# A change to a kernel

A Trainium2 kernel in raw Bass. Each change is traced through the code before it is run; then its result is given, and at the end why.

## The inputs

From the reference program:

~~~python
D_MODEL = 1024
BATCH = 1
SEQ = 512
DEPTH = 2
DEC_BATCH = 8
DEC_SEQ = 16
PAST_LEN = 256
CHUNK = 64
HEAD_DIM = 64
N_MLSTM_HEADS = 4
N_ATT_HEADS = 8
N_POOL_GROUPS = 4
POOL_GROUP_DIM = 64
POOL_WINDOWS = (2, 4, 8, 16)
POOL_HIST = 15
D_MLSTM = N_MLSTM_HEADS * HEAD_DIM
D_ATT = N_ATT_HEADS * HEAD_DIM
D_POOL = N_POOL_GROUPS * POOL_GROUP_DIM
D_MIX = D_MLSTM + D_ATT + D_POOL
N_IDX_HEADS = 4
D_IDX = 64
TOPK_MAX = 256
IDX_QBLK = 32
N_BUCKETS = 32
MAX_DISTANCE = 128
D_FF = 2816
N_EXPERTS = 8
TOP_K = 2
D_FF_EXPERT = 1408
N_DENSE = (DEPTH + 1) // 2
N_MOE = DEPTH // 2
D_IN = 4 * D_MLSTM + 2 * N_MLSTM_HEADS + 3 * D_ATT + N_IDX_HEADS * D_IDX + D_IDX + N_IDX_HEADS + D_POOL
FORGET_BIAS = 3.0
EPS = 1e-6
kernel_name = 'hybrid_streaming_mlstm_dsa_pool_step'
_drawn_inputs = setup_inputs
def setup_inputs(seed: int = 0) -> dict:
    key = jax.random.key(seed)
    keys = list(jax.random.split(key, 40))
    counter = [0]
    def nrm(shape, scale=1.0):
        k = keys[counter[0]]
        counter[0] += 1
        return jax.random.normal(k, shape, jnp.float32) * scale
    D = D_MODEL
    inputs = {
        'x_prompt': nrm((BATCH, SEQ, D)),
        'x_sample': nrm((DEC_BATCH, DEC_SEQ, D)),
        'c_prompt': nrm((BATCH, D)),
        'c_sample': nrm((DEC_BATCH, D)),
        'cache_k': nrm((DEPTH, DEC_BATCH, PAST_LEN, N_ATT_HEADS, HEAD_DIM)),
        'cache_v': nrm((DEPTH, DEC_BATCH, PAST_LEN, N_ATT_HEADS, HEAD_DIM)),
        'cache_kidx': nrm((DEPTH, DEC_BATCH, PAST_LEN, D_IDX)),
        'state_C': nrm((DEPTH, DEC_BATCH, N_MLSTM_HEADS, HEAD_DIM, HEAD_DIM), 0.5),
        'state_n': nrm((DEPTH, DEC_BATCH, N_MLSTM_HEADS, HEAD_DIM)),
        'state_m': nrm((DEPTH, DEC_BATCH, N_MLSTM_HEADS)),
        'state_pool': nrm((DEPTH, DEC_BATCH, POOL_HIST, D_POOL)),
        'rel_bias': nrm((N_BUCKETS, N_ATT_HEADS), 0.5),
        'norm_g': 1.0 + nrm((DEPTH, 2, D), 0.02),
        'w_ada': nrm((DEPTH, D, 6 * D), 0.5 * D ** -0.5),
        'b_ada': nrm((DEPTH, 6 * D), 0.02),
        'w_in': nrm((DEPTH, D, D_IN), D ** -0.5),
        'b_gates': jnp.concatenate([nrm((DEPTH, N_MLSTM_HEADS), 0.1),
                                    FORGET_BIAS + nrm((DEPTH, N_MLSTM_HEADS), 0.1)], axis=-1),
        'w_pool': nrm((DEPTH, N_POOL_GROUPS, POOL_GROUP_DIM, POOL_GROUP_DIM), POOL_GROUP_DIM ** -0.5),
        'pool_scale': 1.0 + nrm((DEPTH, D_POOL), 0.02),
        'w_out': nrm((DEPTH, D_MIX, D), D_MIX ** -0.5),
        'w1': nrm((N_DENSE, D, D_FF), D ** -0.5),
        'w3': nrm((N_DENSE, D, D_FF), D ** -0.5),
        'w2': nrm((N_DENSE, D_FF, D), D_FF ** -0.5),
        'w_router': nrm((N_MOE, D, N_EXPERTS), D ** -0.5),
        'b_router': nrm((N_MOE, N_EXPERTS), 0.01),
        'we1': nrm((N_MOE, N_EXPERTS, D, D_FF_EXPERT), D ** -0.5),
        'we3': nrm((N_MOE, N_EXPERTS, D, D_FF_EXPERT), D ** -0.5),
        'we2': nrm((N_MOE, N_EXPERTS, D_FF_EXPERT, D), D_FF_EXPERT ** -0.5),
        'final_g': 1.0 + nrm((D,), 0.02),
    }
    return inputs
def setup_inputs(seed=0):
    import zlib
    import numpy as np
    out = dict(_drawn_inputs(seed))
    spreads = {}
    factors = {'pool_scale': 4.941, 'b_router': 5.067, 'final_g': 2.933}
    for name, (base, spread) in spreads.items():
        noise = np.random.default_rng([zlib.crc32(name.encode()), seed]).standard_normal(out[name].shape)
        drawn = base * np.exp(spread * noise) if base else spread * noise
        out[name] = __import__('jax').numpy.asarray(drawn.astype(out[name].dtype))
    for name, factor in factors.items():
        out[name] = (out[name] * factor).astype(out[name].dtype)
    return out
~~~

## The kernel

This version passes the check below. Parts that the changes do not touch are left out, as marked.

~~~python
import math
from contextlib import ExitStack
import numpy as np
import concourse.bass as bass
from concourse import mybir
P = 128
D = 1024
KD = D // P
TP = 512
NB, TS = 8, 16
T = TP + NB * TS
NT = T // P
NTP = TP // P
DEPTH = 2
PAST = 256
NH, HD = 8, 64
# ... lines 17 to 20 left out
KEYS_S = PAST + TS
SEL_P = min(256, TP // 4)
SEL_S = min(256, KEYS_S // 4)
# ... lines 24 to 29 stand in the diff
MARK = -3e38
SCALE = HD ** -0.5
NBUK = 32
NREL = 640
# ... lines 34 to 36 left out
NSLOT = 4
SLOT = 2816
Z_CHUNKS = ["mq", "mk", "mo", "mv", "iq", "ik", "aq0", "aq1", "ak0", "ak1", "av0", "av1", "pu"]
OUT_CHUNKS = 4
W2_CHUNKS = [2, 2, 2, 1, 1]
EXPERT_CHUNKS = NF + len(W2_CHUNKS)
# ... lines 43 to 50 left out
def shape_constants():
# ... lines 52 to 56 left out
    c["causal"] = np.stack([caus, np.where(own, caus, NEG)], 1).astype(np.float32)
    c["batch_of"] = (p[:, None] // TS == np.arange(NB)).astype(np.float32)
    c["batch_row"] = np.broadcast_to((p[None, :] // TS == np.arange(NB)[:, None]).reshape(1, -1),
# ... lines 60 to 66 stand in the diff
    c["restart"] = np.broadcast_to(rst, (MH, PADS)).copy()
    rel = np.arange(NREL) - (TP - 1)
    half, exact = NBUK // 2, NBUK // 4
    n = np.abs(rel)
# ... lines 71 to 85 left out
class Tally:
    def __init__(self):
        self.count, self.step, self.i, self.start = {}, {}, None, {}
    def add(self, name, n=1):
        self.count[name] = self.count.get(name, 0) + n
# ... lines 91 to 93 left out
        if self.i is None or name not in self.step:
            return c
        return self.i * self.step[name] + (c - self.first * self.step[name])
    def enter(self, i, steps, first=0):
        self.i, self.step, self.first = i, steps, first
        self.start = dict(self.count)
    def leave(self, trips):
        for name, c in self.count.items():
            used = c - self.start.get(name, 0)
            assert used == self.step.get(name, 0), (name, used, self.step.get(name))
            self.count[name] = c + used * (trips - 1)
        self.i = None
def z_units():
    out, b = [], 0
    for q, chunk in enumerate(Z_CHUNKS):
# ... lines 109 to 116 left out
            b += 2
        if chunk == "ik":
            for t in range(NT):
# ... lines 120 to 126 stand in the diff
    AX = mybir.AxisListType.X
    ctx = ExitStack()
    with ctx:
        def sb(name, shape):
            return ctx.enter_context(nc.sbuf_tensor(name, shape, F32))
        def sem(name):
            return ctx.enter_context(nc.semaphore(name))
        def along(ap, axis, n):
            u = ap.unsqueeze(axis)
            s = list(u.shape)
            s[axis] = n
            return u.broadcast_to(s)
        XT = sb("residual_t", [P, KD, T])
        HT = sb("hidden_t", [P, KD, T])
        MIX = sb("mix_t", [P, KD, T])
        WR = sb("weight_ring", [P, NSLOT, SLOT])
        MOD = sb("modulation_t", [P, DEPTH, 6 * KD, 1 + NB])
        VEC = sb("vectors_t", [P, 2 * P])
        ident = sb("ident", [P, P])
        ones = sb("ones", [P, P])
# ... lines 147 to 157 left out
        REG = sb("region", [P, 16400])
        TMP = sb("scratch", [P, 4750])
        V_ADA, V_NORM, V_FIN, V_POOL = 0, DEPTH * 6 * KD, P, P + KD
        def carver(t):
            at = [0]
            def carve(*shape, parts=P):
                n = int(np.prod(shape))
                v = t[0:parts, at[0]:at[0] + n]
                at[0] += n
                assert at[0] <= t.shape[1], at[0]
                names = "abcd"[:len(shape)]
                if len(shape) > 1:
                    v = v.rearrange(f"p ({' '.join(names)}) -> p {' '.join(names)}",
                                    **{k: s for k, s in zip(names[1:], shape[1:])})
                return v
            return carve
# ... lines 174 to 178 left out
        MQ, MK = r(2, T), r(2, T)
        IQ, IK = r(2, T), r(T)
        AV = r(NT, NH * HD)
        MVA = r(NT, MH, HD + 1)
        MO = r(NT, MH * HD)
# ... lines 184 to 190 stand in the diff
        CT9 = r(KD, 1 + NB)
        restart = carver(MIX[:, 0:2, :].rearrange("p k t -> p (k t)"))(PADS, parts=MH)
        batch_row = carver(SEL[:, :])(NB, P)
        h = carver(HTf)
# ... lines 195 to 227 left out
        KOUT, KIO, PUO = h(2, NH * HD), h(NT, HD), h(2, 2 * P)
        g = carver(TMP)
        RS, NT2, NTS = g(T), g(2, T), g(P)
# ... lines 231 to 239 stand in the diff
        stage_done = sem("stage_done")
        act_link, dve_link = sem("act_link"), sem("dve_link")
        weights_in = [sem(f"weights_in{s}") for s in range(NSLOT)]
        weights_used = sem("weights_used")
        x_in, consts_in, bias_out, bias_in = sem("x_in"), sem("consts_in"), sem("bias_out"), sem("bias_in")
        silu_c_ready, bias_row_ready = sem("silu_c_ready"), sem("bias_row_ready")
        squares_ready, root_ready = sem("squares_ready"), sem("root_ready")
        scaled_ready, modulated = sem("scaled_ready"), sem("modulated")
        state_in, state_out = sem("state_in"), sem("state_out")
        forget_abs_ready, softplus_ready = sem("forget_abs_ready"), sem("softplus_ready")
        exponents_ready, gates_ready, decay_rows_ready = sem("exponents_ready"), sem("gates_ready"), sem("decay_rows_ready")
        tokens_ready = sem("tokens_ready")
        masked_q_ready = sem("masked_q_ready")
        intra_logs_ready = sem("intra_logs_ready")
        max_rows_ready, decays_log_ready, decays_ready = sem("max_rows_ready"), sem("decays_log_ready"), sem("decays_ready")
        pool_rows_ready = sem("pool_rows_ready")
        intra_ready, key_weights_ready, h_ready, state_ready = sem("intra_ready"), sem("key_weights_ready"), sem("h_ready"), sem("state_ready")
        kidx_in, kidx_t_ready = sem("kidx_in"), sem("kidx_t_ready")
        relu_ready, relu_used = sem("relu_ready"), sem("relu_used")
        bias_head_in = [sem("bias_head_in0"), sem("bias_head_in1")]
        bias_head_used = sem("bias_head_used")
        logits_ready, exp_ready, probs_ready, pv_done = sem("logits_ready"), sem("exp_ready"), sem("probs_ready"), sem("pv_done")
        q_blocks_ready = sem("q_blocks_ready")
        kv_in = [sem("kv_in0"), sem("kv_in1")]
        kv_t_done, k_t_ready = sem("kv_t_done"), sem("k_t_ready")
# ... lines 265 to 272 stand in the diff
        UNITS = z_units()
        STATE_INS = 16 * 6
        STATE_OUTS = 2 * 16 * 3
        tiles = lambda t: slice(t * P, (t + 1) * P)
        SAMPLE = slice(TP, T)
# ... lines 278 to 282 left out
        ctx.enter_context(nc.allow_non_contiguous_dma(reason="a few rows of gate biases and states"))
        block = ctx.enter_context(nc.Block())
        @block.sync
        def _(sp):
            n = Tally()
            slots = Tally()
            def chunk(parts):
                q = slots.count.get("q", 0)
                slots.count["q"] = q + 1
                before = n.add("weights_used") - NSLOT
                if q >= NSLOT:
                    sp.wait_ge(weights_used, before)
                for dst, src in parts(WR[:, q % NSLOT, :]):
                    sp.dma_start(dst, src).then_inc(weights_in[q % NSLOT], 16)
            def rows(w):
                return w.rearrange("(k p) n -> p k n", p=P)
            def cols(w, spans):
                total = sum(s[1] for s in spans)
                def parts(slot):
# ... lines 302 to 308 left out
            sp.dma_start(XIN[:, 0:NTP, :], a["x_prompt"].rearrange("a (t p) d -> p (a t) d", p=P)).then_inc(x_in, 16)
            sp.dma_start(XIN[:, NTP, :], a["x_sample"].rearrange("b t d -> (b t) d")).then_inc(x_in, 16)
            for l in range(DEPTH):
                w = a["w_ada"][l, :, :].rearrange("(k p) (m n) -> m p k n", p=P, n=D)
                first = 0
                if l == 0:
                    first = 1
                    for part in range(4):
                        chunk(cols(w[0, :, :, :], [(256 * part, 256)]))
                with sp.Fori(first, 6) as i:
                    n.enter(i, {"weights_used": 4}, first)
                    q0 = slots.count.get("q", 0)
# ... lines 321 to 325 left out
            for l in range(DEPTH):
# ... lines 327 to 332 left out
                             "ik": [(C_IK, HD), (C_IK, HD), (C_MI, 8), (C_IW, 4)]}[name]
                    chunk(cols(w, spans))
# ... lines 335 to 341 stand in the diff
                    if l % 2 == 0:
                        w1, w3 = (a[x][l // 2, :, :].rearrange("(k p) (e n) -> e p k n", p=P, e=2) for x in ("w1", "w3"))
                        w2 = a["w2"][l // 2, :, :].rearrange("(e k p) n -> e p k n", p=P, e=2)
# ... lines 345 to 351 stand in the diff
                            return [(view[:, :, 0, :], w1[:, :, tiles(f)]), (view[:, :, 1, :], w3[:, :, tiles(f)])]
                        chunk(up)
                    at = 0
# ... lines 355 to 362 stand in the diff
                for dst, src in pairs:
                    pool.dma_start(dst, src).then_inc(s, 16)
            def after(stage):
                pool.wait_ge(stage_done, 3 * (STAGES.index(stage) + 1))
            load(consts_in,
# ... lines 368 to 371 left out
                 (ROWS[0:V_NORM, 0, :], a["b_ada"].rearrange("l (k p) -> (l k) p", p=P)),
                 (ROWS[V_NORM:P, 0, :], a["norm_g"].rearrange("l i (k p) -> (l i k) p", p=P)),
# ... lines 374 to 379 stand in the diff
            for hd in range(NH):
                load(bias_in, (BS[hd * TS:(hd + 1) * TS, :],
                               bass.AP(bias_rows.tensor, hd * P * NREL + TP - 1 - PAST, [[NREL - 1, TS], [1, KEYS_S]])))
            for l in range(DEPTH):
# ... lines 384 to 427 left out
                for t in range(NT):
                    pool.wait_ge(k_rows_ready, l * NT + t + 1)
                    dst = (o["new_k_prompt"][l, 0, tiles(t), :, :].rearrange("t h d -> t (h d)") if t < NTP
# ... lines 431 to 437 left out
                for b in range(NB):
                    load(tok_out, (o["new_pool_sample"][l, b, :, :], PUO[(b + 1) * TS - HIST:(b + 1) * TS, 1, :]))
                if l % 2:
                    after(f"norm2_{l}")
# ... lines 442 to 448 stand in the diff
                    dst = (o["y_prompt"][0, tiles(t), half * TP:(half + 1) * TP] if t < NTP
                           else o["y_sample"].rearrange("b t d -> (b t) d")[:, half * TP:(half + 1) * TP])
                    load(y_out[(2 * t + half) % 4], (dst, YO[:, (2 * t + half) % 4, :]))
# ... lines 452 to 456 left out
                pool.wait_ge(k_rows_out[s], 16 * K_ROWS[s] * DEPTH)
        @block.tensor
# ... lines 459 to 464 stand in the diff
            def take(s, inc=1):
                wait(s, n.add(s.name, inc))
            def claim(*banks):
                for b in banks:
                    if holder[b]:
# ... lines 470 to 476 stand in the diff
                    holder[b] = done
                return done
            def mm(out, lhsT, rhs, first, last):
                return nc.tensor.matmul(out, lhsT, rhs, start=first, stop=last)
            def tr(out, in_):
                k = in_.shape[0]
                return nc.tensor.transpose(out, in_, ident[0:k, 0:k])
            def free_weights(ins):
                if release[0]:
                    ins.then_inc(weights_used, 1)
                    release[0] = False
            def arrived(q, dmas=1):
                take(weights_in[q % NSLOT], 16 * dmas)
            def stage(name):
                pe.drain().then_inc(stage_done, 1)
# ... lines 492 to 498 stand in the diff
            for k in range(KD):
                b = 2 * (k % 4)
# ... lines 501 to 511 left out
            wait(silu_c_ready, 1)
# ... lines 513 to 563 left out
            for l in range(DEPTH):
# ... lines 565 to 684 left out
                unit = 0
# ... lines 686 to 818 left out
                q += OUT_CHUNKS
                pe.drain().then_inc(weights_used, 1)
                release[0] = False
# ... lines 822 to 845 stand in the diff
                        arrivals[weights_in[(q + j) % NSLOT].name] += 32 if j < NF else 16
                    n.enter(i, {"act_drained": NF, "dve_drained": NF + KD, "ffn_act_ready": NF, **arrivals})
                    loop_starts()
# ... lines 849 to 899 left out
        def _(act):
            n = Tally()
            def take(s, inc=1):
                act.wait_ge(s, n.add(s.name, inc))
            def func(out, in_, f, **kw):
                return nc.scalar.activation(out, in_, f, **kw)
            def copy(out, in_):
                return func(out, in_, ACT.Copy)
            def drained(ins):
                ins.then_inc(act_drained, 1)
            def link(ins):
                ins.then_inc(act_link, 1)
                take(act_link)
            def also(s):
                act.drain().then_inc(s, 1)
            def stage(name):
                act.drain().then_inc(stage_done, 1)
                act.wait_ge(stage_done, 3 * (STAGES.index(name) + 1))
# ... lines 918 to 947 left out
            for l in range(DEPTH):
# ... lines 949 to 951 left out
                for kind, chunk, name, part, banks, who in UNITS:
# ... lines 953 to 956 left out
                    if kind == "f":
                        dst = {"mq": MQ[:, part, 0:TP], "mk": MK[:, part, 0:TP], "iq": IQ[:, part, 0:TP], "ik": IK[:, 0:TP],
# ... lines 959 to 1001 left out
                unit = 0
# ... lines 1003 to 1056 left out
                for half in range(2):
                    at = slice(half * HD, (half + 1) * HD)
                    scale = lambda k: VEC[at, V_POOL + 2 * l + k:V_POOL + 2 * l + k + 1]
                    for k in range(2):
                        take(for_act)
                        drained(func(MIX[at, 6 + k, 0:TP], PS[at, 1 + 2 * half + k, :], ACT.Identity, scale=scale(k)))
                    take(for_act)
                    func(MIX[at, 6, SAMPLE], PS[at, 5 + half, 0:P], ACT.Identity, scale=scale(0))
                    drained(func(MIX[at, 7, SAMPLE], PS[at, 5 + half, P:2 * P], ACT.Identity, scale=scale(1)))
# ... lines 1066 to 1073 left out
                stage(f"out{l}")
                for s in range(2):
                    act.wait_ge(k_rows_out[s], 16 * K_ROWS[s] * (l + 1))
# ... lines 1077 to 1094 stand in the diff
                        take(for_act)
                        take(silu_used)
                        func(SG[:, f % 2, 0:TP], PS[:, 4 * (f % 2), :], ACT.Silu)
                        drained(func(SG[:, f % 2, SAMPLE], PS[:, 4 * (f % 2) + 1, 0:P], ACT.Silu))
# ... lines 1099 to 1111 left out
        def _(dve):
            n = Tally()
            v = nc.vector
            def take(s, inc=1):
                dve.wait_ge(s, n.add(s.name, inc))
            def link(ins):
                ins.then_inc(dve_link, 1)
                take(dve_link)
            def drained(ins, then_read=False):
                ins.then_inc(dve_drained, 1)
                k = n.add("dve_drained")
                if then_read:
                    dve.wait_ge(dve_drained, k)
            def also(s):
                dve.drain().then_inc(s, 1)
            def stage(name):
                dve.drain().then_inc(stage_done, 1)
                dve.wait_ge(stage_done, 3 * (STAGES.index(name) + 1))
            def copy(out, in_):
                return v.tensor_copy(out, in_)
            def tt(out, x, y, op):
                return v.tensor_tensor(out, x, y, op)
            def stt(out, x, s, y, op0, op1):
                return v.scalar_tensor_tensor(out=out, in0=x, scalar=s, in1=y, op0=op0, op1=op1)
# ... lines 1136 to 1175 left out
            for l in range(DEPTH):
# ... lines 1177 to 1181 left out
                for kind, chunk, name, part, banks, who in UNITS:
# ... lines 1183 to 1186 left out
                    if kind == "f":
# ... lines 1188 to 1190 left out
                        dst = {"mq": MQ[:, part, SAMPLE], "mk": MK[:, part, SAMPLE], "iq": IQ[:, part, SAMPLE], "ik": IK[:, SAMPLE],
# ... lines 1192 to 1306 left out
                unit = 0
                for t in (1, 2, 3, NTP):
# ... lines 1309 to 1321 left out
                    count = SEL_P if t < NTP else SEL_S
# ... lines 1323 to 1413 left out
                drained(copy(KIO[:, :, :], PS[:, 2, 0:NT * HD].rearrange("p (t d) -> p t d", t=NT)))
# ... lines 1415 to 1430 left out
                for s in range(2):
                    dve.wait_ge(k_rows_out[s], 16 * K_ROWS[s] * (l + 1))
# ... lines 1433 to 1439 stand in the diff
                    drained(tt(RLG[:, :, 0:NE], PS[:, 0, 0:NT * NE].rearrange("p (t e) -> p t e", t=NT),
                               along(BRB[:, :], 1, NT), ALU.add), True)
                    for t in range(NT):
                        ins = v.max(TT8[:, t, :], RLG[:, t, 0:NE])
                    link(ins)
                    tt(E2[:, :], TT8[:, :, 1], TT8[:, :, 0], ALU.subtract).then_inc(pair_diff_ready, 1)
# ... lines 1446 to 1450 left out
                    for t in range(NT):
                        ins = v.match_replace(RM2[:, t, :], RU8[:, t, :], RM1[:, t, :], MARK)
                    link(ins)
# ... lines 1454 to 1469 stand in the diff
                with dve.Fori(0, trips) as i:
                    n.enter(i, {"banks_for_dve": NF + KD, "dve_drained": NF + KD, "silu_ready": NF, "ffn_act_ready": NF})
                    for f in range(NF):
                        b = 4 * (f % 2) + 2
# ... lines 1474 to 1482 stand in the diff
                    for m in range(KD):
                        b = 2 * (m % 4)
                        take(for_dve)
                        tt(MIX[:, m, 0:TP], MIX[:, m, 0:TP], PS[:, b, :], ALU.add)
                        drained(tt(MIX[:, m, SAMPLE], MIX[:, m, SAMPLE], PS[:, b + 1, 0:P], ALU.add))
# ... lines 1488 to 1502 left out
def kernel(**inputs):
# ... lines 1504 to 1509 left out
    for name in _INS:
        x = _np.ascontiguousarray(inputs[name])
        arrays[f"in_{name}"] = x
# ... lines 1513 to 1522 stand in the diff
~~~

## The check

Each version is built for the chip and then run in the instruction-level simulator with its race detector on. The run must end, and the outputs must be finite and agree with the reference within bounds. A version can fail by a data race, a semaphore race, a deadlock, NaN or inf, wrong values, a read of memory that it has not written, or a refusal by the build. The simulator fills memory that was never written with NaN and refuses most reads of bytes that still belong to an earlier tile.

## Change 1, to the kernel above

~~~diff
--- before.py
+++ after.py
@@ -24,6 +24,9 @@
 FE = 1408
 NF = FE // P
 NE = 8
+PASS = 256
+MAX_PASSES = NE + 2 * T // PASS
+NW = PASS // P
 EPS = 1e-6
 NEG = -1e30
 INADM = -2e38
@@ -60,7 +63,10 @@
                                      (P, NB * P)).astype(np.float32).reshape(P, NB, P).copy()
     c["spread"] = (own_spread()).astype(np.float32)
     c["delta4"] = np.broadcast_to(np.eye(MH)[:, :, None], (MH, MH, P)).astype(np.float32).copy()
-    c["sel8"] = np.broadcast_to(np.eye(NE)[:, :, None], (NE, NE, P)).astype(np.float32).copy()
+    c["before"] = (p[:, None] < p[None, :]).astype(np.float32)
+    c["pass_numbers"] = np.arange(16, dtype=np.float32)[None, :]
+    c["token_ids"] = (p[:, None] + P * np.arange(NT)[None, :]).astype(np.float32)
+    c["no_tokens"] = np.zeros((MAX_PASSES * PASS, 1), np.int32)
     rst = np.ones(PADS, np.float32)
     rst[0:TP:P] = 0
     rst[TP::TS + 1] = 0
@@ -120,7 +126,8 @@
                 out.append(("t", q, "small", t, (b % 8,), "dve"))
                 b += 1
     return out
-def build(nc, a, c, o, bias_rows):
+def build(nc, a, c, o, d):
+    bias_rows = d["bias_rows"]
     F32 = mybir.dt.float32
     ACT = mybir.ActivationFunctionType
     ALU = mybir.AluOpType
@@ -184,7 +191,11 @@
         PUP, PUS = r(2, HIST + TP), r(2, NB, HIST + TS)
         SM = r(NT, 12)
         r = carver(REG)
-        ACTT, CB, SG = r(NF, T), r(NE, T), r(2, T)
+        ACTT, SG = r(NF, T), r(2, T)
+        r = carver(REG)
+        GR, XG, ACTM, YB, SGM, HRB = r(NW, D), r(KD, PASS), r(NF, PASS), r(NW, D), r(2, PASS), r(NT, D)
+        r = carver(REG)
+        YA, YC = r(2, D), r(2, D)
         r = carver(REG)
         XIN, CIN, ROWS = r(NT, D), r(D, parts=1 + NB), r(2, P)
         BROW, BUK, RBT = r(NH, NREL), r(NREL, parts=NBUK), r(NH, parts=NBUK)
@@ -231,9 +242,17 @@
         g = carver(TMP)
         RLG, RM1, RM2, RMK = g(NT, 16), g(NT, 16), g(NT, 16), g(NT, 8)
         TT8, RT8, RU8, E2, GA, GB = g(NT, 8), g(NT, 8), g(NT, 8), g(NT), g(NT), g(NT)
-        COMB, BRB, WRT, COMBT, SEL8 = g(NT, NE), g(NE), g(KD, NE), g(T, parts=NE), g(NE, P, parts=NE)
+        BRB, WRT, BEFORE, PNUM, TOKF = g(NE), g(KD, NE), g(P), g(16, parts=1), g(NT)
+        MS, SLOT_OF, S1F, S2F = g(NT, NE), g(NT, NE), g(NT), g(NT)
+        CNT, NPASS, CUM, OFF, ETAB = g(NE), g(NE), g(NE), g(NE), g(16, NE, parts=1)
+        ETABF, CMB = g(16, parts=1), g(4, P)
         g = carver(TMP)
         YO = g(4, TP)
+        I32 = mybir.dt.int32
+        SLOT1, SLOT2, TOKI = (ctx.enter_context(nc.sbuf_tensor(x, [P, NT], I32)) for x in ("slot1", "slot2", "token_ids"))
+        PASSES = ctx.enter_context(nc.sbuf_tensor("passes", [1, 32], I32))
+        IDX = ctx.enter_context(nc.sbuf_tensor("pass_tokens", [P, NW], I32))
+        NOTE = ctx.enter_context(nc.sbuf_tensor("wait_carriers", [P, 2], F32))
         PS = ctx.enter_context(nc.psum_tensor("banks", [P, 8, 512], F32))
         for_act, for_dve = sem("banks_for_act"), sem("banks_for_dve")
         act_drained, dve_drained = sem("act_drained"), sem("dve_drained")
@@ -265,8 +284,16 @@
         pool_in, pooled_ready = sem("pool_in"), sem("pooled_ready")
         k_rows_ready, tok_out = sem("k_rows_ready"), sem("tok_out")
         k_rows_out = [sem("k_rows_out0"), sem("k_rows_out1")]
-        router_in, pair_diff_ready, pair_exp_ready, comb_ready = sem("router_in"), sem("pair_diff_ready"), sem("pair_exp_ready"), sem("comb_ready")
+        router_in, pair_diff_ready, pair_exp_ready = sem("router_in"), sem("pair_diff_ready"), sem("pair_exp_ready")
         silu_ready, silu_used, ffn_act_ready = sem("silu_ready"), sem("silu_used"), sem("ffn_act_ready")
+        slots_clear, slots_out, h_rows_ready, h_rows_out = sem("slots_clear"), sem("slots_out"), sem("h_rows_ready"), sem("h_rows_out")
+        masks_ready, slots_ready = sem("masks_ready"), sem("slots_ready")
+        moe_for_act, moe_for_dve = sem("moe_banks_for_act"), sem("moe_banks_for_dve")
+        moe_act_drained, moe_dve_drained = sem("moe_act_drained"), sem("moe_dve_drained")
+        pass_tokens_in, gathered_in, gathered_used = sem("pass_tokens_in"), sem("gathered_in"), sem("gathered_used")
+        moe_y_ready, moe_y_out, spare_filled = sem("moe_y_ready"), sem("moe_y_out"), sem("spare_filled")
+        pair_in = [sem("pair_in0"), sem("pair_in1")]
+        first_scaled, pair_summed, pair_used = sem("first_scaled"), sem("pair_summed"), sem("pair_used")
         y_rows_ready = sem("y_rows_ready")
         y_out = [sem(f"y_out{s}") for s in range(4)]
         K_ROWS = (3, 2)
@@ -335,7 +362,11 @@
                 w = rows(a["w_out"][l, :, :])
                 for part in range(OUT_CHUNKS):
                     chunk(cols(w, [(256 * part, 256)]))
-                trips = 2 if l % 2 == 0 else NE
+                if l % 2:
+                    sp.wait_ge(slots_ready, l // 2 + 1)
+                    trips = sp.value_load(PASSES[0:1, 0:1], min_val=NE, max_val=MAX_PASSES)
+                else:
+                    trips = 2
                 with sp.Fori(0, trips) as i:
                     n.enter(i, {"weights_used": EXPERT_CHUNKS})
                     q0 = slots.count["q"]
@@ -345,7 +376,8 @@
                     else:
                         w1, w3, w2 = (a[x][l // 2, :, :, :].rearrange("e (k p) n -> e p k n", p=P)
                                       for x in ("we1", "we3", "we2"))
-                    w1, w3, w2 = (x[bass.ds(i, 1), :, :, :].rearrange("e p k n -> p (e k) n") for x in (w1, w3, w2))
+                    e = sp.value_load(PASSES[0:1, bass.ds(i + 1, 1)], min_val=0, max_val=NE - 1) if l % 2 else i
+                    w1, w3, w2 = (x[bass.ds(e, 1), :, :, :].rearrange("e p k n -> p (e k) n") for x in (w1, w3, w2))
                     for f in range(NF):
                         def up(slot, f=f):
                             view = slot[:, 0:KD * 2 * P].rearrange("p (k w n) -> p k w n", w=2, n=P)
@@ -355,8 +387,8 @@
                     for blocks in W2_CHUNKS:
                         chunk(cols(w2, [(at, blocks * P)]))
                         at += blocks * P
-                    slots.count["q"] = q0 + EXPERT_CHUNKS * trips
-                    n.leave(trips)
+                    slots.count["q"] = q0 + EXPERT_CHUNKS * 2
+                    n.leave(2)
         @block.gpsimd
         def _(pool):
             def load(s, *pairs):
@@ -374,6 +406,7 @@
                  (ROWS[0:KD, 1, :], a["final_g"].rearrange("(k p) -> k p", p=P)),
                  (ROWS[KD:KD + 2 * DEPTH, 1, :], a["pool_scale"].rearrange("l (k p) -> (l k) p", p=P)),
                  (BUK[:, :], c["bucket"]), (RBT[:, :], a["rel_bias"]))
+            load(slots_clear, (d["token_of_slot"], c["no_tokens"]))
             pool.wait_ge(bias_row_ready, 1)
             load(bias_out, (bias_rows.rearrange("h p i -> p h i"), BROW[:, :, :]))
             pool.wait_ge(bias_out, 16)
@@ -442,7 +475,43 @@
                     load(router_in,
                          (WRT[:, :, :], a["w_router"][l // 2, :, :].rearrange("(k p) e -> p k e", p=P)),
                          (BRB[:, :], a["b_router"][l // 2:l // 2 + 1, :].broadcast_to([P, NE])),
-                         (SEL8[:, :, :], c["sel8"]))
+                         (BEFORE[:, :], c["before"]), (PNUM[:, :], c["pass_numbers"]), (TOKF[:, :], c["token_ids"]))
+                    for t in range(NT):
+                        pool.wait_ge(h_rows_ready, t + 1)
+                        load(h_rows_out, (d["h_rows"][tiles(t), :], HRB[:, t, :]))
+                    extra = d["y_rows"][NE * PASS:MAX_PASSES * PASS, :].rearrange("(r t p) n -> r p t n", t=NT, p=P)
+                    load(spare_filled, *((extra[r, :, :, :], HRB[:, :, :]) for r in range((MAX_PASSES - NE) * NW // NT)))
+                    pool.wait_ge(slots_clear, 16)
+                    pool.wait_ge(slots_ready, 1)
+                    for t in range(NT):
+                        for slot in (SLOT1, SLOT2):
+                            pool.indirect_dma_start(
+                                d["token_of_slot"], bass.IndirectOffsetOnAxis(ap=slot[:, t:t + 1], axis=0),
+                                TOKI[:, t:t + 1], None, bounds_check=MAX_PASSES * PASS - 1).then_inc(slots_out, 16)
+                    pool.wait_ge(slots_out, 16 * 2 * NT)
+                    pool.wait_ge(h_rows_out, 16 * NT)
+                    passes = pool.value_load(PASSES[0:1, 0:1], min_val=NE, max_val=MAX_PASSES)
+                    by_slot = d["token_of_slot"].rearrange("(i s p) o -> i p (s o)", s=NW, p=P)
+                    with pool.Fori(0, passes) as i:
+                        pool.wait_ge(gathered_used, i * 2 + 1)
+                        pool.dma_start(IDX[:, :], by_slot[bass.ds(i, 1), :, :].rearrange("i p s -> p (i s)"))\
+                            .then_inc(pass_tokens_in, 16)
+                        pool.wait_ge(pass_tokens_in, i * 16 + 16)
+                        nc.gpsimd.tensor_tensor(NOTE[:, 0:1], ident[:, 0:1], ident[:, 0:1], ALU.add).then_inc(gathered_used, 1)
+                        for part in range(NW):
+                            pool.indirect_dma_start(
+                                GR[:, part, :], None, d["h_rows"],
+                                bass.IndirectOffsetOnAxis(ap=IDX[:, part:part + 1], axis=0),
+                                bounds_check=T - 1).then_inc(gathered_in, 16)
+                    after(f"ffn{l}")
+                    for t in range(NT):
+                        if t >= 2:
+                            pool.wait_ge(pair_used, t - 1)
+                        for dst, slot in ((YA, SLOT1), (YC, SLOT2)):
+                            pool.indirect_dma_start(
+                                dst[:, t % 2, :], None, d["y_rows"],
+                                bass.IndirectOffsetOnAxis(ap=slot[:, t:t + 1], axis=0),
+                                bounds_check=MAX_PASSES * PASS - 1).then_inc(pair_in[t % 2], 16)
             for t in range(NT):
                 for half in range(2):
                     pool.wait_ge(y_rows_ready, 2 * t + half + 1)
@@ -459,6 +528,7 @@
         def _(pe):
             n = Tally()
             holder = [None] * 8
+            signals = {"act": (for_act, act_drained), "dve": (for_dve, dve_drained)}
             release = [False]
             def wait(s, value):
                 pe.wait_ge(s, value)
@@ -470,7 +540,7 @@
                         wait(*holder[b])
                         holder[b] = None
             def hand(ins, who, *banks):
-                ready, drained = (for_act, act_drained) if who == "act" else (for_dve, dve_drained)
+                ready, drained = signals[who]
                 ins.then_inc(ready, 1)
                 done = (drained, n.add(drained.name))
                 for b in banks:
@@ -492,7 +562,7 @@
                 wait(stage_done, 3 * (STAGES.index(name) + 1))
             def loop_starts():
                 holder[:] = [None] * 8
-                for s in (act_drained, dve_drained):
+                for _, s in signals.values():
                     wait(s, n.value(s.name))
             wait(consts_in, 16 * CONST_LOADS)
             wait(x_in, 32)
@@ -822,24 +892,100 @@
                 stage(f"out{l}")
                 norm(f"norm2_{l}")
                 if l % 2:
-                    take(router_in, 48)
-                    claim(0)
                     for t in range(NT):
+                        for half in range(2):
+                            b = 4 + (2 * t + half) % 4
+                            claim(b)
+                            for k in range(4):
+                                ins = tr(PS[:, b, tiles(k)], HT[:, 4 * half + k, tiles(t)])
+                            hand(ins, "act", b)
+                        if t == 0:
+                            take(router_in, 80)
+                            claim(0)
+                            for u in range(NT):
+                                for k in range(KD):
+                                    ins = mm(PS[:, 0, u * NE:(u + 1) * NE], HT[:, k, tiles(u)], WRT[:, k, :],
+                                             k == 0, k == KD - 1)
+                            hand(ins, "dve", 0)
+                    take(masks_ready)
+                    claim(1)
+                    for t in range(NT):
+                        out = PS[:, 1, t * NE:(t + 1) * NE]
+                        for u in range(t):
+                            mm(out, ones[:, :], MS[:, u, :], u == 0, False)
+                        mm(out, BEFORE[:, :], MS[:, t, :], t == 0, True)
+                    for u in range(NT):
+                        ins = mm(PS[:, 1, 64:64 + NE], ones[:, :], MS[:, u, :], u == 0, u == NT - 1)
+                    hand(ins, "dve", 1)
+                stage(f"route{l}")
+                if l % 2:
+                    signals.update(act=(moe_for_act, moe_act_drained), dve=(moe_for_dve, moe_dve_drained))
+                    holder[:] = [None] * 8
+                    passes = pe.value_load(PASSES[0:1, 0:1], min_val=NE, max_val=MAX_PASSES)
+                    with pe.Fori(0, passes) as i:
+                        arrivals = {w.name: 0 for w in weights_in}
+                        for j in range(EXPERT_CHUNKS):
+                            arrivals[weights_in[(q + j) % NSLOT].name] += 32 if j < NF else 16
+                        n.enter(i, {"moe_act_drained": 1 + NF + 2 * len(W2_CHUNKS), "moe_dve_drained": 1 + NF,
+                                    "ffn_act_ready": NF, "gathered_in": 16 * NW, **arrivals})
+                        take(gathered_in, 16 * NW)
                         for k in range(KD):
-                            ins = mm(PS[:, 0, t * NE:(t + 1) * NE], HT[:, k, tiles(t)], WRT[:, k, :], k == 0, k == KD - 1)
-                    hand(ins, "dve", 0)
-                    take(comb_ready)
-                    claim(1, 2)
+                            for part in range(NW):
+                                ins = tr(PS[:, k // 2, (k % 2) * PASS + part * P:(k % 2) * PASS + (part + 1) * P],
+                                         GR[:, part, tiles(k)])
+                            if k == 3:
+                                first = hand(ins, "act", 0, 1)
+                        second = hand(ins, "dve", 2, 3)
+                        pe.drain().then_inc(gathered_used, 1)
+                        wait(*first)
+                        wait(*second)
+                        for f in range(NF):
+                            arrived(q + f, 2)
+                            Wf = WR[:, (q + f) % NSLOT, 0:KD * 2 * P].rearrange("p (k w n) -> p k w n", w=2, n=P)
+                            for which, who in ((0, "act"), (1, "dve")):
+                                b = (2 * f + which) % 8
+                                claim(b)
+                                for k in range(KD):
+                                    ins = mm(PS[:, b, 0:PASS], Wf[:, k, which, :], XG[:, k, :], k == 0, k == KD - 1)
+                                    if k == 0 and which == 0:
+                                        free_weights(ins)
+                                hand(ins, who, b)
+                            release[0] = True
+                        unit = 2 * NF
+                        for j, blocks in enumerate(W2_CHUNKS):
+                            arrived(q + NF + j)
+                            Wf = WR[:, (q + NF + j) % NSLOT, 0:NF * blocks * P].rearrange("p (f n) -> p f n", n=blocks * P)
+                            for part in range(NW):
+                                b = unit % 8
+                                unit += 1
+                                claim(b)
+                                for f in range(NF):
+                                    if j == 0 and part == 0:
+                                        take(ffn_act_ready)
+                                    ins = mm(PS[:, b, 0:blocks * P], ACTM[:, f, tiles(part)], Wf[:, f, :],
+                                             f == 0, f == NF - 1)
+                                    if f == 0 and part == 0:
+                                        free_weights(ins)
+                                hand(ins, "act", b)
+                            release[0] = True
+                        pe.drain().then_inc(weights_used, 1)
+                        release[0] = False
+                        loop_starts()
+                        n.leave(2)
+                    signals.update(act=(for_act, act_drained), dve=(for_dve, dve_drained))
+                    stage(f"ffn{l}")
                     for t in range(NT):
-                        ins = tr(PS[0:NE, 1 + t // NTP, (t % NTP) * P:(t % NTP + 1) * P], COMB[:, t, :])
-                    wait(*hand(ins, "act", 1, 2))
-                    for e in range(NE):
-                        b = 2 * (e % 4)
-                        claim(b, b + 1)
-                        mm(PS[:, b, :], SEL8[:, e, :], COMBT[:, 0:TP], True, True)
-                        hand(mm(PS[:, b + 1, 0:P], SEL8[:, e, :], COMBT[:, SAMPLE], True, True), "act", b, b + 1)
-                stage(f"route{l}")
-                trips = NE if l % 2 else 2
+                        take(pair_summed)
+                        for half in range(2):
+                            b = 2 * (t % 2) + half
+                            claim(b)
+                            for k in range(4):
+                                ins = tr(PS[:, b, tiles(k)], YA[:, t % 2, tiles(4 * half + k)])
+                            hand(ins, "dve", b)
+                        pe.drain().then_inc(pair_used, 1)
+                    stage(f"resid{l}")
+                    continue
+                trips = 2
                 with pe.Fori(0, trips) as i:
                     arrivals = {w.name: 0 for w in weights_in}
                     for j in range(EXPERT_CHUNKS):
@@ -1077,18 +1223,51 @@
                 act.wait_ge(tok_out, 16 * TOK_OUTS * (l + 1))
                 norm(f"norm2_{l}", lambda k: mod(l, 4, k)[:, 0:1], lambda k: mod(l, 3, k)[:, 0:1])
                 if l % 2:
+                    for t in range(NT):
+                        for half in range(2):
+                            take(for_act)
+                            drained(copy(HRB[:, t, half * TP:(half + 1) * TP], PS[:, 4 + (2 * t + half) % 4, :]))
+                        also(h_rows_ready)
                     take(pair_diff_ready)
                     func(E2[:, :], E2[:, :], ACT.Exp).then_inc(pair_exp_ready, 1)
-                    take(for_act)
-                    copy(COMBT[:, 0:TP], PS[0:NE, 1, :])
-                    drained(copy(COMBT[:, SAMPLE], PS[0:NE, 2, 0:P]))
-                    for e in range(NE):
-                        b = 2 * (e % 4)
-                        take(for_act)
-                        copy(CB[:, e, 0:TP], PS[:, b, :])
-                        drained(copy(CB[:, e, SAMPLE], PS[:, b + 1, 0:P]))
+                    act.drain().then_inc(moe_y_out, 16)
                 stage(f"route{l}")
-                trips = NE if l % 2 else 2
+                if l % 2:
+                    passes = act.value_load(PASSES[0:1, 0:1], min_val=NE, max_val=MAX_PASSES)
+                    y_of = d["y_rows"].rearrange("(i s p) n -> i p s n", s=NW, p=P)
+                    with act.Fori(0, passes) as i:
+                        n.enter(i, {"moe_banks_for_act": 1 + NF + NW * len(W2_CHUNKS), "silu_used": NF})
+                        take(moe_for_act)
+                        copy(XG[:, 0:2, :].rearrange("p k t -> p (k t)"), PS[:, 0, :])
+                        copy(XG[:, 2:4, :].rearrange("p k t -> p (k t)"), PS[:, 1, :]).then_inc(moe_act_drained, 1)
+                        for f in range(NF):
+                            take(moe_for_act)
+                            take(silu_used)
+                            func(SGM[:, f % 2, :], PS[:, 2 * f % 8, 0:PASS], ACT.Silu).then_inc(moe_act_drained, 1)
+                            also(silu_ready)
+                        act.wait_ge(moe_y_out, i * 16 + 16)
+                        unit, at = 2 * NF, 0
+                        for blocks in W2_CHUNKS:
+                            for part in range(NW):
+                                take(moe_for_act)
+                                copy(YB[:, part, at:at + blocks * P], PS[:, unit % 8, 0:blocks * P]).then_inc(moe_act_drained, 1)
+                                unit += 1
+                            at += blocks * P
+                        also(moe_y_ready)
+                        act.wait_ge(spare_filled, 16 * (MAX_PASSES - NE) * NW // NT)
+                        act.wait_ge(moe_y_ready, i + 1)
+                        act.dma_start(y_of[bass.ds(i, 1), :, :, :].rearrange("i p s n -> p (i s) n"), YB[:, :, :])\
+                            .then_inc(moe_y_out, 16)
+                        n.leave(2)
+                    act.wait_ge(moe_y_out, passes * 16 + 16)
+                    copy(NOTE[:, 1:2], ident[:, 0:1])
+                    stage(f"ffn{l}")
+                    for t in range(NT):
+                        take(pair_in[t % 2], 32)
+                        func(YA[:, t % 2, :], YA[:, t % 2, :], ACT.Identity, scale=GA[:, t:t + 1]).then_inc(first_scaled, 1)
+                    stage(f"resid{l}")
+                    continue
+                trips = 2
                 with act.Fori(0, trips) as i:
                     n.enter(i, {"banks_for_act": NF, "silu_used": NF})
                     for f in range(NF):
@@ -1433,7 +1612,7 @@
                 dve.wait_ge(tok_out, 16 * TOK_OUTS * (l + 1))
                 norm(f"norm2_{l}", lambda k: mod(l, 4, k)[:, 1:], lambda k: mod(l, 3, k)[:, 1:])
                 if l % 2:
-                    dve.wait_ge(router_in, 48 * (l // 2 + 1))
+                    dve.wait_ge(router_in, 80 * (l // 2 + 1))
                     for x in (RLG, RT8, RU8):
                         link(v.memset(x[:, :, :], MARK))
                     take(for_dve)
@@ -1454,16 +1633,73 @@
                     v.tensor_scalar(RMK[:, :, :], RM2[:, :, 0:NE], MARK, None, ALU.is_equal)
                     link(v.tensor_scalar(RM2[:, :, NE:], RM1[:, :, 0:NE], MARK, None, ALU.is_equal))
                     take(pair_exp_ready)
-                    tt(RMK[:, :, :], RMK[:, :, :], RM2[:, :, NE:], ALU.subtract)
+                    link(tt(RMK[:, :, :], RMK[:, :, :], RM2[:, :, NE:], ALU.subtract))
+                    tt(MS[:, :, :], RMK[:, :, :], RM2[:, :, NE:], ALU.add).then_inc(masks_ready, 1)
                     link(v.tensor_scalar(GA[:, :], E2[:, :], 1.0, None, ALU.add))
                     link(v.reciprocal(GA[:, :], GA[:, :]))
                     link(tt(GB[:, :], GA[:, :], E2[:, :], ALU.mult))
-                    tt(COMB[:, :, :], RM2[:, :, NE:], along(GA[:, :], 2, NE), ALU.mult)
-                    link(tt(RMK[:, :, :], RMK[:, :, :], along(GB[:, :], 2, NE), ALU.mult))
-                    tt(COMB[:, :, :], COMB[:, :, :], RMK[:, :, :], ALU.add).then_inc(comb_ready, 1)
-                v.memset(MIX[:, :, :], 0.0)
+                    take(for_dve)
+                    copy(SLOT_OF[:, :, :], PS[:, 1, 0:NT * NE].rearrange("p (t e) -> p t e", t=NT))
+                    drained(copy(CNT[:, :], PS[:, 1, 64:64 + NE]), True)
+                    link(v.tensor_scalar(NPASS[:, :], CNT[:, :], float(PASS), 1.0, ALU.is_gt, ALU.add))
+                    link(v.tensor_scalar(CNT[:, :], CNT[:, :], float(2 * PASS), None, ALU.is_gt))
+                    link(tt(NPASS[:, :], NPASS[:, :], CNT[:, :], ALU.add))
+                    link(v.tensor_tensor_scan(CUM[:, :], ones[:, 0:NE], NPASS[:, :], 0.0, ALU.mult, ALU.add))
+                    link(tt(OFF[:, :], CUM[:, :], NPASS[:, :], ALU.subtract))
+                    link(v.tensor_scalar(OFF[:, :], OFF[:, :], float(PASS), None, ALU.mult))
+                    link(tt(SLOT_OF[:, :, :], SLOT_OF[:, :, :], along(OFF[:, :], 1, NT), ALU.add))
+                    tt(RM1[:, :, 0:NE], SLOT_OF[:, :, :], RM2[:, :, NE:], ALU.mult)
+                    link(tt(RM1[:, :, NE:], SLOT_OF[:, :, :], RMK[:, :, :], ALU.mult))
+                    v.reduce_sum(S1F[:, :], RM1[:, :, 0:NE], AX)
+                    v.reduce_sum(S2F[:, :], RM1[:, :, NE:], AX)
+                    link(tt(ETAB[:, :, :], along(CUM[0:1, :], 1, 16), along(PNUM[:, :], 2, NE), ALU.is_le))
+                    link(v.reduce_sum(ETABF[:, :], ETAB[:, :, :], AX))
+                    link(v.tensor_scalar(ETABF[:, :], ETABF[:, :], float(NE - 1), None, ALU.min))
+                    copy(PASSES[:, 0:1], CUM[0:1, NE - 1:NE])
+                    copy(PASSES[:, 1:17], ETABF[:, :])
+                    copy(SLOT1[:, :], S1F[:, :])
+                    copy(SLOT2[:, :], S2F[:, :])
+                    copy(TOKI[:, :], TOKF[:, :])
+                    also(slots_ready)
+                    v.memset(CMB[:, 0, 0:1], 0.0).then_inc(gathered_used, 1)
+                else:
+                    v.memset(MIX[:, :, :], 0.0)
                 stage(f"route{l}")
-                trips = NE if l % 2 else 2
+                if l % 2:
+                    passes = dve.value_load(PASSES[0:1, 0:1], min_val=NE, max_val=MAX_PASSES)
+                    with dve.Fori(0, passes) as i:
+                        n.enter(i, {"moe_banks_for_dve": 1 + NF, "silu_ready": NF})
+                        take(moe_for_dve)
+                        copy(XG[:, 4:6, :].rearrange("p k t -> p (k t)"), PS[:, 2, :])
+                        copy(XG[:, 6:8, :].rearrange("p k t -> p (k t)"), PS[:, 3, :]).then_inc(moe_dve_drained, 1)
+                        for f in range(NF):
+                            take(silu_ready)
+                            take(moe_for_dve)
+                            tt(ACTM[:, f, :], SGM[:, f % 2, :], PS[:, (2 * f + 1) % 8, 0:PASS], ALU.mult).then_inc(moe_dve_drained, 1)
+                            also(ffn_act_ready)
+                            also(silu_used)
+                        n.leave(2)
+                    stage(f"ffn{l}")
+                    for t in range(NT):
+                        take(pair_in[t % 2], 32)
+                        take(first_scaled)
+                        stt(YA[:, t % 2, :], YC[:, t % 2, :], GB[:, t:t + 1], YA[:, t % 2, :], ALU.mult, ALU.add)\
+                            .then_inc(pair_summed, 1)
+                        for half in range(2):
+                            ks = slice(4 * half, 4 * half + 4)
+                            take(for_dve)
+                            src = PS[:, 2 * (t % 2) + half, :].rearrange("p (k t) -> p k t", k=4)
+                            gates = MOD[:, l, 5 * KD + 4 * half:5 * KD + 4 * half + 4, :]
+                            if t < NTP:
+                                ins = tt(CMB[:, :, :], src, gates[:, :, 0:1].broadcast_to([P, 4, P]), ALU.mult)
+                            else:
+                                ins = tt(CMB[:, :, :].rearrange("p k (b t) -> p k b t", t=TS),
+                                         src.rearrange("p k (b t) -> p k b t", t=TS), along(gates[:, :, 1:], 3, TS), ALU.mult)
+                            drained(ins, True)
+                            link(tt(XT[:, ks, tiles(t)], XT[:, ks, tiles(t)], CMB[:, :, :], ALU.add))
+                    stage(f"resid{l}")
+                    continue
+                trips = 2
                 if l == 0:
                     v.memset(NTS[:, 0:1], 0.0).then_inc(silu_used, 1)
                     v.memset(NTS[:, 1:2], 0.0).then_inc(silu_used, 1)
@@ -1474,9 +1710,7 @@
                         take(silu_ready)
                         take(for_dve)
                         tt(ACTT[:, f, 0:TP], SG[:, f % 2, 0:TP], PS[:, b, :], ALU.mult)
-                        drained(tt(ACTT[:, f, SAMPLE], SG[:, f % 2, SAMPLE], PS[:, b + 1, 0:P], ALU.mult), bool(l % 2))
-                        if l % 2:
-                            tt(ACTT[:, f, :], ACTT[:, f, :], CB[:, bass.ds(i, 1), :].rearrange("p e t -> p (e t)"), ALU.mult)
+                        drained(tt(ACTT[:, f, SAMPLE], SG[:, f % 2, SAMPLE], PS[:, b + 1, 0:P], ALU.mult))
                         also(ffn_act_ready)
                         n.add("ffn_act_ready")
                         also(silu_used)
@@ -1513,10 +1747,13 @@
         a[name] = nc.dram_tensor(f"in_{name}", x.shape, _mybir.dt.from_np(x.dtype), kind="ExternalInput").ap()
     for name, x in shape_constants().items():
         arrays[f"const_{name}"] = x
-        c[name] = nc.dram_tensor(f"const_{name}", x.shape, _mybir.dt.float32, kind="ExternalInput").ap()
+        c[name] = nc.dram_tensor(f"const_{name}", x.shape, _mybir.dt.from_np(x.dtype), kind="ExternalInput").ap()
     for name, shape in _OUTS:
         o[name] = nc.dram_tensor(f"out_{name}", shape, _mybir.dt.float32, kind="ExternalOutput").ap()
-    bias_rows = nc.dram_tensor("bias_rows", (NH, P, NREL), _mybir.dt.float32, kind="Internal").ap()
-    build(nc, a, c, o, bias_rows)
+    f32, i32 = _mybir.dt.float32, _mybir.dt.int32
+    d = {name: nc.dram_tensor(name, shape, dt, kind="Internal").ap() for name, shape, dt in (
+        ("bias_rows", (NH, P, NREL), f32), ("h_rows", (T, D), f32), ("y_rows", (MAX_PASSES * PASS, D), f32),
+        ("token_of_slot", (MAX_PASSES * PASS, 1), i32))}
+    build(nc, a, c, o, d)
     r = _run(nc, [arrays], core_ids=[0])
     return tuple(r.results[0][f"out_{name}"] for name, _ in _OUTS)
~~~

### Trace

1. Hunks in order.
 - Constants: PASS=256, NW=2, MAX_PASSES=8+1280//256=13. `sel8` goes; `before`, `pass_numbers`, `token_ids`, `no_tokens` come.
 - `build` takes the dict `d` of DRAM scratch: `bias_rows`, `h_rows`, `y_rows`, `token_of_slot`.
 - REG is carved again: GR, XG, ACTM, YB, SGM, HRB, then YA, YC. TMP gets router tables and CMB; five small tensors are added.
 - New semaphores replace `comb_ready`.
 - SP: runtime trip count and expert number.
 - Pool: row store, slot scatter, gather loop, pair gather.
 - PE, ACT, DVE: routing, a per-pass loop, a new residual.
 - Host: dtypes and DRAM tensors.

2. Space. REG: 2048+2048+2816+2048+512+5120=14592 of 16400. TMP ends at 1414 of 4750. The small tensors add about 204 bytes per partition; the whole SBUF sum cannot be formed. YA aliases GR and YC aliases XG exactly. Pool reaches YA only past `after(f"ffn{l}")`, which needs the drains of PE, ACT and DVE, so the alias holds.

3. Does HRB (9472..14592) land on live data? ACT writes it after `stage(f"out{l}")` and the `k_rows_out` and `tok_out` waits. The old CB covered 7040..12160 at the same point. Any further state-output waits lie in omitted lines, and no printed reader of the rest remains.

4. Row store. PE transposes HT into banks 4 to 7, `b = 4 + (2 * t + half) % 4`; ACT copies the same banks in the same order. At t=2, `claim(4)` waits for ACT's first drain. Pool stores tile t after `h_rows_ready` t+1, and gathers wait for 80 on `h_rows_out`. Router loads are five, 80, matching both PE and DVE.

5. Can the route phase deadlock? PE issues all ten transposes and the router before `take(masks_ready)`. ACT drains ten, then does exp; DVE needs exp before MS. PE then supplies bank 1 to DVE. There is no cycle.

6. Slot arithmetic. `mm(out, BEFORE, MS[t])` counts p < m, and the `ones` products add the earlier tiles: a rank per expert. Groups share bank 1. The Trainium skill's PSUM page says `first_mm` clears bits of the whole bank but not data; each group closes before the next starts, so finished sums stay. CNT is in columns 64..71. NPASS = 1+(cnt>256)+(cnt>512), which suffices for at most 640. The scan gives inclusive CUM, OFF=(CUM-NPASS)*256. Extra passes total at most 4, so passes ≤ 12 < 13.

7. Is S1F read before it has landed? `reduce_sum(S1F)` has no link, but three later linked instructions on the same in-order engine precede `copy(SLOT1...)`. ETAB counts CUM[e] <= i, which is the expert of pass i; the spare entries are clamped to 7. PASSES columns 0..16 are written, and SP reads at most column 13.

8. Scatter. The zero fill is awaited through `slots_clear`. Ten scatters write distinct slots, since each token-expert pair has its own rank, and `slots_out` 160 is awaited before `by_slot` is read. Unfilled slots hold token 0, a valid row whose result nobody gathers.

9. Gather loop. `gathered_used` starts at 1 from DVE. Pass 0 waits 1, Pool adds 1 and PE's drain adds 1, giving 3; pass 1 waits 3. Middle pass 4 waits 9, last pass 7 (for eight) waits 15. Every wait needs all the increments so far. IDX and GR are rewritten only after PE took `gathered_in` 32(i+1) and drained its transposes. SP's slots: 16 chunks a pass keep `q % 4` fixed; PE frees 11+5 each pass, counting the closing drain.

10. Bank counts per pass. PE hands ACT 1+11+10=22 and DVE 1+11=12, the steps given to `n.enter`. Transposes fill banks 0,1 (ACT) and 2,3 (DVE); `wait(*first)` and `wait(*second)` precede reuse and reading XG. f=10 uses banks 4 and 5; down starts at unit 22, bank 6, on both PE and ACT. `loop_starts` ends the pass with every bank drained.

11. `silu_used`: 2 credits plus 22 from layer 0 make 24; ACT has taken 22, so f=0 and f=1 pass and f=2 needs 25, which DVE gives after f=0. SGM is safe. ACTM of the next pass is written only after PE handed later transposes, and matmuls complete in order.

12. Output of a pass. ACT's `act.drain().then_inc(moe_y_out, 16)` seeds the store semaphore; pass i waits 16i+16, so pass 1 waits for the whole first store. The skill's DMA page says to dedicate one semaphore, 0 at first DMA use. Does the seed break a wait? It is the engine's own earlier increment, and 32 still needs all 16 of the first store; the same engine waits for 16 before pass 0's store. Counts are sound; whether a builder checks that advice is not shown.

13. `y_rows` coverage: passes 0..7 always write rows 0..2047; two spare fills of 640 rows cover 2048..3327. ACT waits for 32, and 16*5*2//5=32. A later pass therefore overwrites spare rows in order. The pair gather follows ACT's final `moe_y_out` wait and the ffn stage.

14. Residual. Tile 0 and tile 2 share half 0: Pool at t=2 waits `pair_used` 1, set after PE's drain behind DVE's sum. `pair_in0` goes 32, 64, 96. ACT scales YA by GA, DVE adds YC*GB, PE transposes into banks 0..3, DVE multiplies by the gate and adds to XT. CMB is rewritten only after `link`. Tile 4 uses [P,4,8,16], three free dimensions.

15. Are removed waits missed? `comb_ready` and the COMBT drain go with all their users. `MIX` is no longer cleared in the odd layer, whose branch skips MIX and ends in `continue`. The even layer keeps its memset and two trips. `resid{l}` must be in STAGES, whose lines are left out.

16. The riskiest accesses are the runtime-count loop's reuse of GR and IDX, closed by `pool.wait_ge(gathered_used, i * 2 + 1)`, and the seeded store semaphore of step 12. No certain fault appears; builder refusal of the seed or of an unseen name is the leftover risk. The forecast is that the version should pass.

Verdict before the run: it passes the check (chance of passing: 75 in 100).

### Result

The version passed the check.

## Why change 1 passed

A near version failed with a data race:

~~~text
RaceCondition: Single-core race (core 0)
WRITE(scratch) without proper synchronization with prior op READ(scratch) which is Pool instruction #226, but this WRITE is only synchronized with Pool instructions through #221.
Prior Instruction I-819 :  PL TensorTensor wait:S[pass_tokens_in]>=R[Pool_tmp_816] out=[dt.float32@wait_carriers_set:[[2, 128], [1, 1]]] in=[dt.float32@scratch_set+631:[[4750, 128], [1, 1]], dt.float32@scratch_set+631:[[4750, 128], [1, 1]]] op=AluOpType.add  update:S[gathered_used]++1
[cut]
~~~

From that version to this one:

~~~diff
--- before.py
+++ after.py
@@ -292,5 +292,5 @@
         moe_act_drained, moe_dve_drained = sem("moe_act_drained"), sem("moe_dve_drained")
         pass_tokens_in, gathered_in, gathered_used = sem("pass_tokens_in"), sem("gathered_in"), sem("gathered_used")
-        moe_y_ready, moe_y_out = sem("moe_y_ready"), sem("moe_y_out")
+        moe_y_ready, moe_y_out, spare_filled = sem("moe_y_ready"), sem("moe_y_out"), sem("spare_filled")
         pair_in = [sem("pair_in0"), sem("pair_in1")]
         first_scaled, pair_summed, pair_used = sem("first_scaled"), sem("pair_summed"), sem("pair_used")
@@ -480,4 +480,6 @@
                         pool.wait_ge(h_rows_ready, t + 1)
                         load(h_rows_out, (d["h_rows"][tiles(t), :], HRB[:, t, :]))
+                    extra = d["y_rows"][NE * PASS:MAX_PASSES * PASS, :].rearrange("(r t p) n -> r p t n", t=NT, p=P)
+                    load(spare_filled, *((extra[r, :, :, :], HRB[:, :, :]) for r in range((MAX_PASSES - NE) * NW // NT)))
                     pool.wait_ge(slots_clear, 16)
                     pool.wait_ge(slots_ready, 1)
@@ -496,5 +498,5 @@
                             .then_inc(pass_tokens_in, 16)
                         pool.wait_ge(pass_tokens_in, i * 16 + 16)
-                        nc.gpsimd.tensor_tensor(NOTE[:, 0:1], TOKF[:, 0:1], TOKF[:, 0:1], ALU.add).then_inc(gathered_used, 1)
+                        nc.gpsimd.tensor_tensor(NOTE[:, 0:1], ident[:, 0:1], ident[:, 0:1], ALU.add).then_inc(gathered_used, 1)
                         for part in range(NW):
                             pool.indirect_dma_start(
@@ -1253,4 +1255,5 @@
                             at += blocks * P
                         also(moe_y_ready)
+                        act.wait_ge(spare_filled, 16 * (MAX_PASSES - NE) * NW // NT)
                         act.wait_ge(moe_y_ready, i + 1)
                         act.dma_start(y_of[bass.ds(i, 1), :, :, :].rearrange("i p s n -> p (i s) n"), YB[:, :, :])\
@@ -1258,5 +1261,5 @@
                         n.leave(2)
                     act.wait_ge(moe_y_out, passes * 16 + 16)
-                    copy(NOTE[:, 1:2], TOKF[:, 0:1])
+                    copy(NOTE[:, 1:2], ident[:, 0:1])
                     stage(f"ffn{l}")
                     for t in range(NT):
~~~

The place that broke most easily is the Pool add that carries the semaphore increment in the pass loop. Here it reads `ident[:, 0:1]`; the near version read `TOKF[:, 0:1]`, which lies in scratch. Recounting the scratch carve puts TOKF at element 631, the `scratch_set+631` of the message. The add is Pool instruction #226, and the later scratch write was ordered with Pool only through #221.

The count explains the gap. Pass i+1 waits `gathered_used` for 2(i+1)+1, which covers pass i's add, but after the last pass no printed line waits for the add's increment. PE's `take(gathered_in, 16 * NW)` follows the gather DMAs, whose completion does not show that the add finished its read.

The message does not name the writer. Likely it is a later reuse of scratch over element 631: `RS` (0 to 639) or `YO` (0 to 2047) both cover it.

The rule comes from the message: a write must be synchronized with the prior read of that memory. Reading `ident` removes the scratch read, and no printed line rewrites `ident` afterwards. The add's output, `NOTE[:, 0:1]`, has no other printed writer.

The trace in hindsight. The forecast was right, but no step tested the operand that decided the near version. Step 9 recounts the `gathered_used` values correctly (1, 3, 9, 15) and says only "Pool adds 1"; it never asks what that add reads or who waits for the last one.

Step 1 is false in "five small tensors are added": SLOT1, SLOT2, TOKI, PASSES, IDX and NOTE make six. Step 5 is false in "all ten transposes": 5 tiles by 2 halves by 4 make forty, in ten hand-offs.

Steps 3 and 15 rested on left-out lines. The result settles, for build and simulator, the doubts over the seeded `moe_y_out` and the unseen STAGES names; for the chip the seed is not run.

To carry over. When a dummy instruction is added only to carry a semaphore increment, check which buffer it reads and whether anything waits for its last increment before that buffer is reused.
